# A change to a kernel

A Trainium2 kernel in Tile. Each change is traced through the code before it is run; then its result is given, and at the end why.

## The reference

~~~python
import numpy as np
def setup_inputs():
    batch, m, k, n = 16, 512, 1024, 768
    return {
        "x": np.random.randn(batch, m, k).astype(np.float32),
        "weight": np.random.randn(k, n).astype(np.float32),
        "scale": np.float32(0.1),
        "add_value": np.random.randn(batch, m, n).astype(np.float32),
    }
def reference(x: np.ndarray, weight: np.ndarray, scale: float,
              add_value: np.ndarray) -> np.ndarray:
    return (scale * np.matmul(x, weight) + add_value).astype(np.float32)
import numpy as _np_drawn
_drawn = setup_inputs
def setup_inputs():
    _np_drawn.random.seed(67363958)
    return _drawn()
~~~

## The kernel

This version passes the check below.

~~~python
import dataclasses
from contextlib import ExitStack
import concourse.bass as bass
import concourse.tile as tile
from concourse import mybir
from concourse._compat import with_exitstack
P = 128
G = 8
R = 16
X_SLOTS = 16
A_SLOTS = 32
CUT = 512
MM_BUFS = 4
XT_TILES = 4
VA_BUFS = 2
MOVE = 4
AHEAD = 4
HALF_BLOCK, PAST, SYNC_AT = 64, 4, 4
STREAM = [
    ("w", 0, 4), ("w", 4, 4), ("a", 0, 8),
    ("x", 8, 8), ("a", 8, 8), ("x", 16, 8), ("a", 16, 16), ("x", 24, 8),
    ("x", 32, 8), ("a+", 16, 16), ("o", 0, 8), ("o", 9, 6), ("a", 32, 8), ("x", 40, 8),
    ("a", 40, 8), ("x", 48, 8), ("o", 16, 8), ("o", 24, 8), ("a", 48, 8), ("x", 56, 4),
    ("x", 60, 4), ("a", 56, 8), ("o", 32, 16), ("o", 48, 12),
    ("o", 60, 4),
]
FIRST, ENDING = (0, 8), 48
PAIR, TURN_AT = slice(8, 16, 7), 2
BY_POOL = [(122, 6), (0, 98), (98, 24)]
@with_exitstack
def kernel_body(
    ctx: ExitStack,
    tc: tile.TileContext,
    x: bass.AP,
    weight: bass.AP,
    scale: float,
    add_value: bass.AP,
    out: bass.AP,
):
    nc = tc.nc
    bf16 = mybir.dt.bfloat16
    fp32 = mybir.dt.float32
    x_f = x.flatten_outer_dims()
    add_f = add_value.flatten_outer_dims()
    out_f = out.flatten_outer_dims()
    M, K = x_f.shape
    _, N = weight.shape
    T = M // P
    KC = K // (2 * P)
    KJ = 2 * KC
    x_v = x_f.rearrange("(g p t) k -> p g t k", p=P, t=R)
    add_v = add_f.rearrange("(g p t) n -> p g t n", p=P, t=R)
    out_v = out_f.rearrange("(g p t) n -> p g t n", p=P, t=R)
    w_v = weight.rearrange("(c p r) n -> p c (r n)", p=P, r=2)
    def rows(view, s, n):
        assert s // R == (s + n - 1) // R
        return view[:, s // R, s % R:s % R + n, :]
    psum = ctx.enter_context(
        tc.tile_pool(name="psum", bufs=1, space=bass.MemoryType.PSUM))
    xs = nc.alloc_sbuf_tensor("xs", [P, X_SLOTS, K], fp32).ap()
    const = ctx.enter_context(tc.tile_pool(name="const", bufs=1))
    ao = const.tile([P, A_SLOTS, N], fp32, name="ao")
    w_bf = const.tile([P, KJ, N], bf16, name="w_bf")
    va = [const.tile([P, MOVE * KC, 4, 64], bf16, name=f"va{i}") for i in range(VA_BUFS)]
    xt = const.tile([P, XT_TILES, KC, P], fp32, name="xt")
    mm = psum.tile([P, MM_BUFS, 1024], fp32, name="mm")
    end_sem = nc.alloc_semaphore("ending")
    w_sem = [tc.alloc_semaphore(f"w{i}") for i in range(2)]
    x_sem = [tc.alloc_semaphore(f"x{i}") for i in range(X_SLOTS // MOVE)]
    a_sem = tc.alloc_semaphore("a")
    o_sem = [tc.alloc_semaphore(f"o{i}") for i in range(2)]
    aside_sem = tc.alloc_semaphore("aside")
    by_act, by_pool, pool_go, turned, casts, done, made = (
        tc.alloc_semaphore(name)
        for name in ("by_act", "by_pool", "pool_go", "turned", "casts", "done", "made"))
    TURNED = MOVE * VA_BUFS
    MADE = TURNED + 2 + MM_BUFS - 2
    W_AT = A_SLOTS - KJ
    def slot(t):
        return t % A_SLOTS
    def store_pair(eng, p, n):
        assert PAIR.stop <= R and PAIR.stop <= A_SLOTS
        eng.dma_start(out_v[p:p + n, 0, PAIR, :], ao[p:p + n, PAIR, :]).then_inc(aside_sem, 16)
    def sync_engine(eng):
        groups, stores, known = 0, [], {}
        def need(sem, value):
            if known.get(sem, 0) < value:
                eng.wait_ge(sem, value)
                known[sem] = value
        for at, (op, s, n) in enumerate(STREAM):
            if at == SYNC_AT:
                eng.addr_align(HALF_BLOCK, offset=PAST, max_nops=0)
            last = s + n - 1
            if op == "w":
                dst = ao[:, W_AT + s:W_AT + s + n, :].rearrange("p (c r) n -> p c (r n)", r=2)
                move, sem = eng.dma_start(dst, w_v[:, s // 2:(s + n) // 2, :]), w_sem[s // 4]
            elif op == "x":
                k = s % X_SLOTS
                if last >= X_SLOTS:
                    moved = 8 * (last + 1 - X_SLOTS) // MOVE
                    need(by_act, moved)
                    need(by_pool, moved)
                move = eng.dma_start(xs[:, k:k + n, :], rows(x_v, s, n))
                sem = x_sem[k // MOVE]
            elif op == "a":
                if groups:
                    need(a_sem, 16 * groups)
                if last == A_SLOTS - 1:
                    need(casts, KJ)
                if s <= PAIR.start + A_SLOTS <= last:
                    need(aside_sem, 16 * len(BY_POOL))
                if s >= A_SLOTS:
                    i = next(j for j, (a, b) in enumerate(stores) if a <= last - 1 - A_SLOTS < a + b)
                    need(o_sem[i % 2], 16 * (i // 2 + 1))
                move = eng.dma_start(ao[:, slot(s):slot(s) + n, :], rows(add_v, s, n))
                sem = a_sem
                groups += 1
            elif op == "a+":
                need(a_sem, 16 * groups)
                eng.sem_inc(a_sem, 16 * (n // G - 1))
                groups += n // G - 1
                continue
            else:
                i = len(stores)
                if i > 1:
                    need(o_sem[i % 2], 16 * (i // 2))
                need(made, MADE + last + 1)
                move = eng.dma_start(rows(out_v, s, n), ao[:, slot(s):slot(s) + n, :])
                sem = o_sem[i % 2] if s < ENDING else end_sem
                stores.append((s, n))
            move.then_inc(sem, 16)
            if op == "x" and n == 2 * MOVE:
                eng.sem_inc(x_sem[k // MOVE + 1], 16)
    def mover(eng, copy, parity, count, go=None, first=0, turns=T // X_SLOTS):
        if go is None:
            eng.preload_act_table(mybir.ActivationFunctionType.Copy)
        with eng.Fori(16 * (first + 1), 16 * (first + turns) + 1, 16) as i:
            for q in range(X_SLOTS // MOVE):
                eng.wait_ge(x_sem[q], i)
                eng.wait_ge(turned, i + (4 * q - 12) if q < 3 else i)
                if go is not None:
                    eng.sem_inc(go, 1)
                k = MOVE * q
                src = xs[:, k:k + MOVE, :].rearrange("p i (c b k) -> p (i c) b k", b=4, k=64)
                for a in (parity, parity + 2):
                    for b in range(4):
                        copy(va[q % VA_BUFS][32 * b:32 * b + 32, :, a, :],
                             src[32 * a:32 * a + 32, :, b, :]).then_inc(count, 1)
    def vector_engine(eng):
        ao_g = ao.rearrange("p (g t) n -> p g t n", t=G)
        def cast_w(s, n):
            eng.wait_ge(w_sem[s // 4], 16)
            eng.tensor_copy(w_bf[:, s:s + n, :], ao[:, W_AT + s:W_AT + s + n, :]).then_inc(casts, n)
        def turn(move, half, moves=None):
            if half == 0:
                eng.wait_ge(by_act, moves)
                eng.wait_ge(by_pool, moves)
            q = 2 * half * KC
            eng.transpose(
                xt[:, 2 * half:2 * half + 2, :, :].rearrange("p i c m -> p (i c m)"),
                va[move % VA_BUFS][:, q:q + 2 * KC, :, :].bitcast(fp32).rearrange("p c a k -> p (c a k)"),
            ).then_inc(turned, 2)
        def finish(pair, at, products):
            eng.wait_ge(done, products)
            a = ao_g[:, at, 2 * pair:2 * pair + 2, :]
            q = 2 * (pair % 2)
            eng.scalar_tensor_tensor(
                a, mm[:, q:q + 2, 0:N], float(scale), a,
                op0=mybir.AluOpType.mult, op1=mybir.AluOpType.add).then_inc(made, 2)
        def group(i, at, last):
            eng.wait_ge(a_sem, i)
            for p in range(4):
                finish(p, at, i + (4 * p - 12) if p < 3 else i)
                if p < 2 or not last:
                    turn(1 if p < 2 else 0, p % 2, i + 8 if p == 2 else i)
        cast_w(0, 4)
        cast_w(4, 4)
        turn(0, 0, 8)
        turn(0, 1)
        with eng.Fori(16, 2 * T, 16) as i:
            group(i, bass.ds((i // 16 + A_SLOTS // G - 1) % (A_SLOTS // G), 1), False)
        s = slot(T - G) // G
        group(2 * T, slice(s, s + 1), True)
    def product(eng, acc, x_j, w_j, j):
        eng.ldweights(x_j, tile_position=(0, 0))
        for n0, n1 in ((0, CUT), (CUT, N)):
            m = eng.add_instruction(mybir.InstMatmult(
                start_tensor_calc=(j == 0), stop_tensor_calc=(j == KJ - 1),
                tile_size=(P, P), tile_position=(0, 0), ldweights=False,
                name=nc.get_next_instruction_name(), engine=eng.engine,
                ins=[eng.lower_ap(w_j[:, n0:n1]), eng.lower_ap(x_j, for_matmul_weights=True)],
                outs=[eng.lower_ap(acc[:, n0:n1])]))
        return m
    def tensor_engine(eng):
        eng.sem_inc(x_sem[1], 16)
        eng.sem_inc(turned, TURNED)
        eng.sem_inc(made, MADE)
        eng.wait_ge(casts, KJ)
        with eng.Fori(TURNED + 2, TURNED + 2 + T, XT_TILES) as i:
            for q in range(XT_TILES):
                if q % 2 == 0:
                    eng.wait_ge(turned, i + q if q else i)
                    eng.wait_ge(made, i + q if q else i)
                for j in range(KJ):
                    x2 = xt[:, q, j // 2, :].bitcast(bf16).rearrange("p (m r) -> p r m", r=2)
                    m = product(eng, mm[:, q, :], x2[:, j % 2, :], w_bf[:, j, :], j)
                if q % 2:
                    m.then_inc(done, 4)
    for eng in (nc.scalar, nc.vector):
        eng.addr_align(HALF_BLOCK, offset=PAST, max_nops=0)
    s, n = FIRST
    place = dataclasses.replace(xs[:, s:s + n, :], dep_tracking_offset=P * X_SLOTS * K)
    first = nc.sync.dma_start(place, rows(x_v, s, n))
    first.then_inc(x_sem[0], 16)
    tc.no_tile_sem_insts.add(first.ins.name)
    with tc.tile_critical(no_gpsimd_drain=True):
        sync_engine(nc.sync)
        mover(nc.scalar, nc.scalar.copy, 0, by_act)
        mover(nc.gpsimd, nc.gpsimd.tensor_copy, 1, by_pool, pool_go, 0, TURN_AT)
        nc.gpsimd.wait_ge(made, MADE + PAIR.stop)
        for p, n in BY_POOL:
            store_pair(nc.gpsimd, p, n)
        nc.gpsimd.addr_align(HALF_BLOCK, offset=PAST, max_nops=0)
        mover(nc.gpsimd, nc.gpsimd.tensor_copy, 1, by_pool, pool_go, TURN_AT, T // X_SLOTS - TURN_AT)
        vector_engine(nc.vector)
        tensor_engine(nc.tensor)
    ctx.close()
    tc.close()
    tc.compile()
    ending = 16 * sum(op == "o" and s >= ENDING for op, s, n in STREAM)
    nc.sync.wait_ge(end_sem, ending).then_inc(end_sem, -ending)
_INS = ['x', 'weight', 'scale', 'add_value']
_OUTS = [((16, 512, 768), 'float32')]
_NUMBERS = {'scale': 0.10000000149011612}
def kernel(**inputs):
    import numpy as _np
    import concourse.bacc as _bacc
    import concourse.tile as _tile
    from concourse import mybir as _mybir
    from concourse.bass_utils import run_bass_kernel_spmd as _run
    nc = _bacc.Bacc("TRN2", target_bir_lowering=False, num_devices=1)
    arrays, args = {}, []
    for name in _INS:
        if name in _NUMBERS:
            args.append(_NUMBERS[name])
            continue
        a = _np.ascontiguousarray(inputs[name])
        if a.dtype.kind in "iu":
            a = a.astype(_np.int64)
        arrays[f"in_{name}_dram"] = a
        args.append(nc.dram_tensor(f"in_{name}_dram", a.shape, _mybir.dt.from_np(a.dtype), kind="ExternalInput").ap())
    for i, (shape, dtype) in enumerate(_OUTS):
        dt = _mybir.dt.from_np(_np.dtype(dtype))
        args.append(nc.dram_tensor(f"out_{i}_dram", shape, dt, kind="ExternalOutput").ap())
    with _tile.TileContext(nc) as tc:
        kernel_body(tc, *args)
    r = _run(nc, [arrays], core_ids=[0])
    got = tuple(r.results[0][f"out_{i}_dram"] for i in range(len(_OUTS)))
    return got[0]
~~~

## The check

Each version is built for the chip and then run in the instruction-level simulator with its race detector on. The run must end, and the outputs must be finite and agree with the reference within bounds. A version can fail by a data race, a semaphore race, a deadlock, NaN or inf, wrong values, a read of memory that it has not written, or a refusal by the build. The simulator fills memory that was never written with NaN and refuses most reads of bytes that still belong to an earlier tile. Tile gives a tile its slot at its first write; tiles of one tag take their slots in the order in which the code first writes them, while other ready work may be reordered; a deadlock over slots is found when the kernel is built.

## Change 1, to the kernel above

~~~diff
--- before.py
+++ after.py
@@ -15,9 +15,9 @@
 VA_BUFS = 2
 MOVE = 4
 AHEAD = 4
-HALF_BLOCK, PAST, SYNC_AT = 64, 4, 4
+HALF_BLOCK, PAST, SYNC_AT = 64, 4, 2
 STREAM = [
-    ("w", 0, 4), ("w", 4, 4), ("a", 0, 8),
+    ("a", 0, 8),
     ("x", 8, 8), ("a", 8, 8), ("x", 16, 8), ("a", 16, 16), ("x", 24, 8),
     ("x", 32, 8), ("a+", 16, 16), ("o", 0, 8), ("o", 9, 6), ("a", 32, 8), ("x", 40, 8),
     ("a", 40, 8), ("x", 48, 8), ("o", 16, 8), ("o", 24, 8), ("a", 48, 8), ("x", 56, 4),
@@ -81,6 +81,10 @@
     def store_pair(eng, p, n):
         assert PAIR.stop <= R and PAIR.stop <= A_SLOTS
         eng.dma_start(out_v[p:p + n, 0, PAIR, :], ao[p:p + n, PAIR, :]).then_inc(aside_sem, 16)
+    def load_weight(eng):
+        for s in (0, 4):
+            dst = ao[:, W_AT + s:W_AT + s + 4, :].rearrange("p (c r) n -> p c (r n)", r=2)
+            eng.dma_start(dst, w_v[:, s // 2:s // 2 + 2, :], single_packet=True).then_inc(w_sem[s // 4], 16)
     def sync_engine(eng):
         groups, stores, known = 0, [], {}
         def need(sem, value):
@@ -91,10 +95,7 @@
             if at == SYNC_AT:
                 eng.addr_align(HALF_BLOCK, offset=PAST, max_nops=0)
             last = s + n - 1
-            if op == "w":
-                dst = ao[:, W_AT + s:W_AT + s + n, :].rearrange("p (c r) n -> p c (r n)", r=2)
-                move, sem = eng.dma_start(dst, w_v[:, s // 2:(s + n) // 2, :]), w_sem[s // 4]
-            elif op == "x":
+            if op == "x":
                 k = s % X_SLOTS
                 if last >= X_SLOTS:
                     moved = 8 * (last + 1 - X_SLOTS) // MOVE
@@ -216,6 +217,8 @@
     with tc.tile_critical(no_gpsimd_drain=True):
         sync_engine(nc.sync)
         mover(nc.scalar, nc.scalar.copy, 0, by_act)
+        nc.gpsimd.wait_ge(x_sem[0], 1)
+        load_weight(nc.gpsimd)
         mover(nc.gpsimd, nc.gpsimd.tensor_copy, 1, by_pool, pool_go, 0, TURN_AT)
         nc.gpsimd.wait_ge(made, MADE + PAIR.stop)
         for p, n in BY_POOL:
~~~

### Trace

**Step 1. The hunks.**
- `SYNC_AT` 4 → 2: the index at which the sync engine's `addr_align` is placed.
- `STREAM` loses the two `"w"` entries, so every later index drops by 2.
- New `load_weight(eng)`: two DMAs with `single_packet=True` from `w_v` into `ao` slots 24–27 and 28–31, each adding 16 to `w_sem[0]` or `w_sem[1]`.
- `sync_engine` loses the `"w"` branch.
- GpSimd gains `wait_ge(x_sem[0], 1)` and `load_weight(nc.gpsimd)`, placed before its first `mover`.

**Step 2. Constants.** M = 8192, T = 64, KC = 4, KJ = 8, `W_AT` = 32 − 8 = 24, `TURNED` = 8, `MADE` = 12. No buffer changes size.

**Step 3. `SYNC_AT`.** Old index 4 is `("a", 8, 8)`. The new list starts `("a",0,8)`, `("x",8,8)`, `("a",8,8)`, so index 2 is the same entry. Two instructions fewer now stand before `addr_align(HALF_BLOCK, offset=PAST, max_nops=0)`. Could the alignment call refuse the new position? Its body is not printed, and the verdict does not rest on it.

**Step 4. The removed branch.** The `"w"` branch held no `need(...)` call and did not touch `groups`, `stores` or `known`. The only thing that leaves is the pair of 16-increments, and those reappear in `load_weight`. The `ending` count looks only at `"o"` entries, so it stays 48.

**Step 5. Shapes of the moved DMAs.** `w_v` is [128, 4, 1536].
- s = 0: source `w_v[:, 0:2, :]`, destination slots 24:28 viewed as [128, 2, 1536], semaphore `w_sem[0]`.
- s = 4: source `w_v[:, 2:4, :]`, destination slots 28:32, semaphore `w_sem[1]`.

The old source was `s // 2:(s + n) // 2` with n = 4, which gives the same ranges. Both sides are fp32, the direction is DRAM to SBUF and no PSUM is touched, so GpSimd may issue the transfer. Each DMA has its own semaphore with an increment of 16. On `single_packet=True` with 6144-byte runs the Trainium skill does not say what the build accepts, so that remains a small open risk of refusal.

**Step 6. Readers and later writers of slots 24–31.** The first read is `cast_w`: `eng.wait_ge(w_sem[s // 4], 16)`, then `tensor_copy(w_bf[:, s:s + n, :], ao[:, W_AT + s:W_AT + s + n, :])`. Each wait is for the full 16 of a semaphore with one producer, so the bytes have landed.

The next writer is `("a", 16, 16)`, with last = 31 = `A_SLOTS - 1`. It passes `need(casts, KJ)` first, and `casts` reaches 8 only after both casts. `("a",0,8)` and `("a",8,8)` write slots 0–15, which are disjoint from the weight. `store_pair` reads slots 8 and 15. The weight staging is therefore ordered on both sides.

**Step 7. Can the new order deadlock?** GpSimd waits on `x_sem[0]`, which the DMA `first` raises without any condition. It then issues two DMAs that wait on nothing. VectorE casts and raises `casts` to 8. TensorE's `sem_inc` calls on `x_sem[1]`, `turned` and `made` come before its `wait_ge(casts, KJ)`, so the movers are not held by the weight. The sync engine issues `("x", 8, 8)` with last = 15 < 16, which needs no wait. `("x",16,8)` needs `by_pool` ≥ 8·8//4 = 16, and GpSimd's mover supplies that after `load_weight` has been issued. The chain has no cycle.

**Step 8. Who increments `x_sem[0]`?** The increments, with k = s % 16:
- `first.then_inc(x_sem[0], 16)` for the load of rows 0–7 into `xs` slots 0–7.
- `("x",16,8)`, `("x",32,8)` and `("x",48,8)`, each with k = 0, so `sem = x_sem[0]` and each adds 16.
- `("x",8,8)` and the other k = 8 entries go to `x_sem[2]`, with `sem_inc(x_sem[3], 16)` beside them.

The existing waits are `eng.wait_ge(x_sem[q], i)` in `mover`. ScalarE runs i = 16, 32, 48, 64. GpSimd runs 16, 32 in its first call and 48, 64 in its second. On `x_sem[0]` every one is a whole multiple of 16 and marks the completion of one DMA. The second increment is held behind `need(by_act, 16)` and `need(by_pool, 16)`, which follow the waits for 16, so two DMAs never share this count in flight.

**Step 9. The new wait, `nc.gpsimd.wait_ge(x_sem[0], 1)`.** Which increment meets a threshold of 1? The Trainium skill, "DMA: Bandwidth & Descriptors", states that a DMA's 16 is not one write. Each participating DMA engine posts its own +1 when its share has landed, the engines finish independently, and only the full 16 means anything about the data. It also gives the rule that a DMA semaphore is waited on in multiples of 16.

`first` writes `xs[:, 0:8, :]` over 128 partitions, so 16 engines take part. The count climbs 0, 1, 2, … 16 in no fixed order. A threshold of 1 is met by whichever of the sixteen increments comes first, with the other fifteen still pending. It falls inside the step 0 → 16 rather than on a boundary, and no single increment is the one it follows. This is a wait that different increments can meet, and it is executed on every schedule, as GpSimd's first instruction in the critical section.

**Step 10. Does that wait also expose data?** The instructions right behind it are the two weight DMAs. They read `weight` and write `ao` slots 24–31, and neither touches `xs`. GpSimd's first read of `xs` is in `mover`, behind `wait_ge(x_sem[0], 16)` and `wait_ge(turned, 4)` at i = 16, q = 0. So no stale byte is read, and the values would be right if the run went on. The wait only paces the weight load, and the fault is confined to the semaphore.

**Step 11. The rest of GpSimd's stream.** Its movers, `wait_ge(made, MADE + PAIR.stop)` at 28, `store_pair` and `aside_sem` at 48 keep their counts. The weight DMAs complete before `casts` reaches 8, long before the end, so `no_gpsimd_drain=True` leaves nothing of them in flight.

**Step 12. Weighing.** Shapes, data ordering and liveness all close (steps 4–7, 10). A refusal over `single_packet` or the alignment would come earlier, at the build, but nothing printed shows one. The wait for 1 on a semaphore that a DMA raises by 16 is certain to be executed, near the start of the run. How the race detector treats a partial DMA count is not printed. If it tolerates the partial count, the version passes, since `wait_ge(w_sem[s // 4], 16)` and `need(casts, KJ)` close the weight's accesses. The forecast is a semaphore race on `x_sem[0]` at GpSimd's new wait.

Verdict before the run: it fails with a semaphore race (chance of passing: 36 in 100).

### Result

The version failed with a semaphore race.

~~~text
SemaphoreRace: Pool (I-192) waits for semaphore $103 x0 >= 1, which can be met part-way through SP (I-69) (incremented it to 16): on hardware the wait may pass before all of it has landed.
~~~

## Trying a fix

Step 9 found it. Pool's I-192 is `nc.gpsimd.wait_ge(x_sem[0], 1)`, $103 is `x_sem[0]`, and SP's I-69 is the load `first`, whose 16 single increments reach threshold 1 part-way. The wait has to count all 16.

~~~diff
--- before.py
+++ after.py
@@ -218,5 +218,5 @@
         sync_engine(nc.sync)
         mover(nc.scalar, nc.scalar.copy, 0, by_act)
-        nc.gpsimd.wait_ge(x_sem[0], 1)
+        nc.gpsimd.wait_ge(x_sem[0], 16)
         load_weight(nc.gpsimd)
         mover(nc.gpsimd, nc.gpsimd.tensor_copy, 1, by_pool, pool_go, 0, TURN_AT)
~~~

The wait now ends only when `first` has landed completely, the same count the mover waits for at i = 16. The next increment of `x_sem[0]`, by `("x", 16, 8)`, follows `need(by_pool, 16)` and so comes after this wait. `first` waits on nothing, so no deadlock arises, and the weight load stays on GpSimd, paced by `x_sem[0]`. The remaining risk is a second fault hidden behind the first, in the moved weight DMAs with `single_packet=True`. Chance of passing: 90 in 100.

The patched version passed the check.

The run confirms that waiting for 16 removes the semaphore race and that the build and the simulator accept the rest of the change; the patched version was not run on a chip. The patch removes the reported fault by changing the program's own wait, which now marks all of `first`. It gives up issuing the weight DMAs while the rest of `first` is still landing, an overlap that needed no data order.

## Why change 1 failed

The Trainium skill, "DMA: Bandwidth & Descriptors", gives the rule: the participating engines finish independently, and a wait on a DMA's semaphore belongs on a multiple of 16. Before the change, only `mover` waited on this semaphore, at 16, 32, 48 and 64, each a whole DMA.

By the code, only the checker objects: the wait guards no data, and GpSimd reads `xs` only after the mover's own wait for 16. A chip run of either version: not run.

The trace in hindsight. Step 9 decided it, with step 8 supplying the producer. Some details elsewhere are false without bearing on the verdict. Step 4 gives the `ending` count as 48, but only `("o", 48, 12)` and `("o", 60, 4)` have s ≥ `ENDING`, so it is 32 before and after the change. Step 7 says that the movers are not held by the weight, which is true only of their first two moves: at q = 2 they wait for `turned` ≥ 12, which VectorE reaches only after both casts. There is still no cycle, because the first two moves alone bring `by_pool` to 16. Step 8 puts a `sem_inc(x_sem[3], 16)` beside every k = 8 entry, but `("x", 56, 4)` has n = 4 and gets none; `("x", 60, 4)` raises `x_sem[3]` there.

Steps 3 and 5 left `addr_align` and `single_packet=True` open, and step 12 did not know how the race detector treats a partial DMA count. The first result shows that the detector rejects the partial wait even though, as step 10 found, no data hangs on it. The patched version keeps the new alignment position and `load_weight` unchanged and passes, so the build accepts both, and the conclusions of steps 5 to 7 on shapes, ordering and liveness are supported, in the simulator only.

To carry over. When a change adds a wait on a semaphore that a DMA raises by 16, list the increments and check that the threshold cannot be met part-way through a DMA: with increments of 16, it falls on a multiple of 16, and no other increment in flight can fill the count. A threshold inside the step is a semaphore race to the checker even when the wait only paces other work.
